# A change to a kernel

A Trainium2 kernel in raw Bass. Each change is traced through the code before it is run; then its result is given, and at the end why.

## The inputs

From the reference program:

~~~python
D_MODEL = 1024
BATCH = 1
SEQ = 512
DEPTH = 2
MLA_HEADS = 8
QK_NOPE_DIM = 64
QK_ROPE_DIM = 32
V_HEAD_DIM = 64
Q_LORA_RANK = 384
KV_LORA_RANK = 256
ROPE_THETA = 10000.0
Q_BLOCK = 128
MLA_WIDTH = MLA_HEADS * V_HEAD_DIM
POOL_WINDOWS = (2, 4, 8, 16)
POOL_GROUP_DIM = 64
POOL_WIDTH = len(POOL_WINDOWS) * POOL_GROUP_DIM
SG_HEADS = 4
SG_HEAD_DIM = 64
SG_WIDTH = SG_HEADS * SG_HEAD_DIM
SG_CHUNK = 128
D_MIX = MLA_WIDTH + POOL_WIDTH + SG_WIDTH
IN_COLS = Q_LORA_RANK + KV_LORA_RANK + QK_ROPE_DIM + POOL_WIDTH + 2 * SG_WIDTH
D_FF = -(-(8 * D_MODEL) // (3 * 256)) * 256
EPS = 1e-6
GRID_W = 64
CTX_LEN = 256
N_EVEN = (DEPTH + 1) // 2
N_ODD = DEPTH // 2
H_A = 4
DK_A = 128
DV_A = 128
H_B = 4
DK_B = 64
DV_B = 128
CONV_W = 3
CHUNK = 32
MIX_W = H_A * DV_A + H_B * DV_B
N_HEADS_C = 8
N_KV_C = 2
GROUP_C = N_HEADS_C // N_KV_C
HEAD_DIM = 128
AXIS_DIM = HEAD_DIM // 2
D_QKV_C = (N_HEADS_C + 2 * N_KV_C) * HEAD_DIM
D_FF_2 = ((8 * D_MODEL // 3 + 255) // 256) * 256
def setup_inputs(seed=0):
    out = dict(first_inputs(seed))
    for name, value in second_inputs(seed + 1).items():
        if name != "x":
            out[name + "_2"] = value
    return out
def setup_inputs(seed=0):
    import zlib
    import numpy as np
    out = dict(_drawn_inputs(seed))
    spreads = {}
    factors = {'q_norm': 8.0,
     'kv_norm': 6.834,
     'norm_g_2': 2.742,
     'hgrn_lb_2': 4.798,
     'ab_out_g_2': 8.0,
     'attn_qk_g_2': 8.0}
    for name, (base, spread) in spreads.items():
        noise = np.random.default_rng([zlib.crc32(name.encode()), seed]).standard_normal(out[name].shape)
        drawn = base * np.exp(spread * noise) if base else spread * noise
        out[name] = __import__('jax').numpy.asarray(drawn.astype(out[name].dtype))
    for name, factor in factors.items():
        out[name] = (out[name] * factor).astype(out[name].dtype)
    return out
~~~

## The kernel

This version passes the check below. Parts that the changes do not touch are left out, as marked.

~~~python
from contextlib import ExitStack, contextmanager
import numpy as np
import concourse.bass as bass
from concourse import mybir
F32 = mybir.dt.float32
F32R = mybir.dt.float32r
I32 = mybir.dt.int32
ALU = mybir.AluOpType
ACT = mybir.ActivationFunctionType
AX = mybir.AxisListType
P = 128
PICKED = 12
SIDE = 16
# ... lines 14 to 17 left out
KD = D // P
# ... lines 19 to 21 left out
NH, NOPE, VD = 8, 64, 64
# ... lines 23 to 28 left out
SLOT = 2048
# ... lines 30 to 134 left out
def build(nc, a, out, scratch, known):
# ... lines 136 to 138 left out
    with ctx:
# ... lines 140 to 158 left out
        hH, hL = keep("hH", [P, KD, T], F32R), keep("hL", [P, KD, T], F32R)
        raw = [keep(f"raw{s}", [P, SLOT]) for s in range(2)]
        WH0 = keep("WH0", [P, SLOT + SIDE], F32R)
        ncol, eps = keep("ncol", [P, 40]), keep("eps", [P, 1])
        WH1 = keep("WH1", [P, SLOT + SIDE], F32R)
        g_mix, g_ffn, g_final, rope_cols = keep("g_mix", [P, DEPTH, KD]), keep("g_ffn", [P, DEPTH, KD]), keep("g_final", [P, KD]), keep("rope_cols", [P, 4])
        WL0 = keep("WL0", [P, SLOT + SIDE], F32R)
        g_q, g_kv, g_pool = keep("g_q", [P, DEPTH, QL // P]), keep("g_kv", [P, DEPTH, KVL // P]), keep("g_pool", [P, DEPTH, 2])
        conv, g_ab = keep("conv", [P, 3, 4]), keep("g_ab", [P, KD])
        WL1 = keep("WL1", [P, SLOT + SIDE], F32R)
        cvec, squared_x, lbs, lbn = keep("cvec", [P, KD, 2]), keep("squared_x", [P, 2, 4]), keep("lbs", [P, 2, HA]), keep("lbn", [P, 2, HA])
        dec = keep("dec", [P, 2, 4])
        WH, WL = (WH0, WH1), (WL0, WL1)
# ... lines 172 to 195 left out
        vtok, _ = lay(end, ("vtok", [P, 4, NH * VD], F32))
        pm, pt0, send = lay(vend, ("pm", [P, 4, T], F32), ("pt0", [P, 4, T], F32))
        pt1, _ = lay(latents, ("pt1", [P, 4, T], F32))
        pt2, _ = lay(latents + size([P, 3, T]) * 2, ("pt2", [P, 4, T], F32))
        pt = (pt0, pt1, pt2)
        prow, vstage = lay(vend, ("prow", [P, 2, T + 2 * PAD], F32))
        pw, pd, vr, _ = lay(vstage, ("pw", [P, 2, T + 2 * PAD], F32), ("pd", [P, 2, T], F32), ("vr", [P, 16], F32))
        vsq, _ = lay(vstage, ("vsq", [P, 4 * SGW], F32))
        qT, kend = lay(send, ("qT", [P, NH, T], F32))
        kT, end1 = lay(kend, ("kT", [P, NH, T], F32))
        posi, posf, posn, _ = lay(send, ("posi", [P, T], I32), ("posf", [P, T], F32), ("posn", [P, T], F32))
        smx, _ = lay(end1, ("smx", [P, 4, 4], F32))
        FH, FL, silu, _ = lay(stage, ("FH", [P, QUARTERS[0], T], F32R), ("FL", [P, QUARTERS[0], T], F32R), ("silu", [P, 2, T], F32))
        w_s, w_sT, w_p, sgrow, _ = lay(stage + 76 * 1024, ("w_s", [P, 4, P], F32), ("w_sT", [P, 4, P], F32),
                                       ("w_p", [P, 2, P], F32), ("sgrow", [P, SGW], F32))
# ... lines 211 to 215 left out
        place_r, _ = lay(lasting2 - size([P, P]) - size([P, 8, P]), ("place_r", [P, 8, P], F32R))
        silu1, _ = lay(arena, ("silu1", [P, 2, T], F32))
        FH1, FL1, ctxend = lay(lasting2, ("FH1", [P, QUARTERS[0], T], F32R), ("FL1", [P, QUARTERS[0], T], F32R))
        cH, cL, ctxT1, _ = lay(lasting2, ("cH", [P, KD, TC], F32R), ("cL", [P, KD, TC], F32R), ("ctxT1", [P, KD, TC], F32))
        ctxin2, _ = lay(lasting2, ("ctxin2", [P, 2, D], F32))
        ctxin, _ = lay(stage + 76 * 1024, ("ctxin", [P, 2, D], F32))
# ... lines 222 to 306 left out
        gained, _ = lay(ctxend + 24 * 1024, ("gained", [P, 4, T], F32))
        ctxT, _ = lay(PT_.part, ("ctxT", [P, KD, TC], F32))
        ra_wk, rb_em, _ = lay(arena, ("ra_wk", [P, T], F32), ("rb_em", [P, T], F32))
# ... lines 310 to 312 left out
        def out_bank(n, k):
            return G[(k + 2) % 4 if n == "t" else k % 4]
# ... lines 315 to 321 left out
        j_qH, _ = lay(j_end, ("j_qH", [P, NH, T], F32R))
        j_kH, c_kH, _ = lay(j_tail, ("j_kH", [P, 2, T], F32R), ("c_kH", [P, 2, TC], F32R))
        c_kL, _ = lay(arena, ("c_kL", [P, 2, TC], F32R))
        j_kL, _ = lay(lasting, ("j_kL", [P, 2, T], F32R))
        j_qL, _ = lay(lasting + size([P, 2, T]) + size([P, 4, 2 * P]), ("j_qL", [P, NH, T], F32R))
# ... lines 327 to 337 left out
        u_more, _ = lay(adaend + size([P, KD, T]), ("u_more", [P, 2, H2], F32))
        u_sum, e = lay(e, ("u_sum", [P, H2], F32))
        assert e <= adaend
        xin, _ = lay(latents, ("xin", [P, 4, D], F32))
        xtok, _ = lay(lasting + 28 * 1024 + SHIFT, ("xtok", [P, 4, D], F32))
        G = [ctx.enter_context(nc.psum_tensor(f"G{i}", [P, 512], F32)) for i in range(4)]
# ... lines 344 to 350 left out
        head_rows, _ = lay(j_tail + size([P, 2, T]) + size([P, 2, TC]), ("head_rows", [P, 2 * P], F32))
# ... lines 352 to 373 left out
        def halves(name):
            return [(f"{name}.{part}{q}", n if part == "gu" else n // 3 * 2 if n == 6 else 2, SLOT if part == "gu" or n == 4 else 2 * n * P)
                    for q, n in enumerate(QUARTERS) for part in ("gu", "dn")]
        def columns_of(p):
            return [(f"{p}.ab", 12, SLOT), (f"{p}.ab12", 1, KD * P), (f"{p}.ab13", 4, SLOT)]
        first, size_of = {}, []
        names = []
        for l in range(DEPTH):
            names += [(f"b{l}.in", 6, SLOT), (f"b{l}.uq", 2, 1536), (f"b{l}.ukv", 1, SLOT), (f"b{l}.o", 4, SLOT)]
# ... lines 383 to 385 left out
        names += [("c.o", 4, SLOT), *columns_of("t"), *halves("c"), ("t.o", 4, SLOT)]
        names += [*halves("t"), ("k.kv", 2, SLOT)]
        names += [("m.qkv", 6, SLOT), ("m.o", 4, SLOT)]
# ... lines 389 to 400 left out
        def come(c, part):
            return 16 * sum(n[part] for n in pieces_of[c % 2:c + 1:2])
        def parts(c):
            return (slice(0, cut_of[c]), slice(cut_of[c], size_of[c]))
        first_tile = [sum(QUARTERS[:q]) for q in range(len(QUARTERS) + 1)]
        first_unit = [sum(QUARTERS[:q]) + KD // 2 * q for q in range(len(QUARTERS))]
        half_of, flush = {}, {}
        most, some = (0, 2, 3, 5, 6, 7, 8), (0, 2, 4, 6, 7, 8)
        for name, places in (("b0", (some, most, most, range(4))), ("t", (range(8),) * 3)):
            for q, slots in enumerate(places):
                for j in slots:
                    half_of[first[f"{name}.gu{q}"] + j] = len(half_of)
            flush[name, len(places) - 1] = (len(half_of) // 2 - 2, 2 if name == "b0" else 4)
        modulations = [(0, b, (0, 1)) for b in range(12)] + [(1, b, (0,)) for b in range(4, 12)] + [(1, b, (0, 1)) for b in range(4)]
        assert len(half_of) == 2 * len(modulations)
        def piece(p):
            return (*modulations[p], (adaw0, adaw1), acc)
        BLOCK = SLOT // 4
        PLAIN = 3
        ORDER = ("a11", "a12", "S2", "S1", "S3", "a22", "S4")
        MADE = ("a11", "a12", "S1", "S3", "S2", "a22", "S4")
        gate_chunk = [first[f"m.gu{q}"] + j for q, count in enumerate(QUARTERS) for j in range(count)]
        seven_from = gate_chunk[PLAIN]
        turn_of, emptied, low_turn = {}, [f"used.{seven_from - 2 + i // 4}" for i in range(8)], {}
        for c in range(seven_from, CHUNKS):
            t = gate_chunk.index(c) if c in gate_chunk else None
            for b in (ORDER if t is not None else range(size_of[c] // BLOCK)):
                turn_of[c, b] = len(emptied)
                emptied.append(f"used.{c}" if t is None else f"m.p{t}.{b}")
            for b in (MADE if t is not None else range(size_of[c] // BLOCK)):
                if b != "S2":
                    low_turn[c, b] = len(low_turn) + 1
        def block_of(buffers, c, b):
            i = turn_of[c, b]
            return buffers[(seven_from + i // 4) % 2][:, SIDE + i % 4 * BLOCK:SIDE + i % 4 * BLOCK + BLOCK]
        RAW_BLOCK = {"a11": 0, "a12": 1, "a21": 2, "a22": 3}
        PAIRED = {"S1": (ht[:, 0, :], sq[:, 0, :]), "S3": (ht[:, 1, :], sq[:, 1, :])}
        def raw_block(c, b):
            i = RAW_BLOCK[b] if b in RAW_BLOCK else b
            return raw[c % 2][:, i * BLOCK:i * BLOCK + BLOCK]
        def block_source(c, b):
            if b in PAIRED:
                return PAIRED[b][gate_chunk.index(c) % 2]
            if b == "S2":
                return S[0]
            return rstd[:, :] if b == "S4" else raw_block(c, b)
        COPIED = {"a21": M[0], "a11": M[1]}
        FIRST, WHOLE, MIDDLE, LAST = G[2], G[3], G[0], G[1]
        def token_sums(i):
# ... lines 450 to 460 stand in the diff
        TURNS = 2 + 2 * DEPTH
        POOLING = 1 + DEPTH
        SIDES = 4 + 1 + 2 + 1
        block = ctx.enter_context(nc.Block())
        passes = {"c": (0, 0, 1), "t": (1, 0, 0), "k": (2, 1, 1), "m": (3, 1, 0)}
        def shift(p, part):
            _, l, v = passes[p]
            return lambda k: mod[:, l, part * KD + k, v:v + 1]
        def gain(p, r):
            return lambda k: mcols[:, passes[p][0], r, k:k + 1]
        UNITS = 4 * HA
        def unit(u):
            h, d, p = u // 4, u // 2 % 2, u % 2
            half = 1 - p if d else p
            return h, d, p, half, slice(half * TC, half * TC + TC)
        HEADS = (NH, NH + 1, *range(NH))
        def step(n, which, z):
            return f"{n}.{which}{z // 2}{z % 2}"
        @block.sync
        def _(sp):
            def load(c, pieces):
                assert len(pieces) == sum(pieces_of[c])
                n = pieces_of[c][0]
                for part, some in enumerate((pieces[:n], pieces[n:])):
                    if c - 2 >= seven_from:
                        if c - 2 in gate_chunk:
                            sp.wait_ge(dve_done, at("dve", f"m.S4.{gate_chunk.index(c - 2)}"))
                            sp.wait_ge(act_done, at("act", f"m.copy.a11.{gate_chunk.index(c - 2)}"))
                            sp.wait_ge(block_low, low_turn[c - 2, ("a12", "a22")[part]])
                        else:
                            sp.wait_ge(block_low, low_turn[c - 2, 1 if part == 0 else size_of[c - 2] // BLOCK - 1])
                    elif c >= 2:
                        sp.wait_ge(weights_lo, 2 * (c - 2) + (1 if part == 0 and cut_of[c] <= cut_of[c - 2] else 2))
                    for dst, src in some:
                        sp.dma_start(dst, src).then_inc(raw_loaded[c % 2][part], 16)
            def columns(c, w, c0, cols=2 * P):
                view = slot(c, KD, cols)(raw)
                src = w[:, bass.ds(c0, cols)].rearrange("(k p) m -> p k m", p=P)
                return [(view[:, 2 * q:2 * q + 2, :], src[:, 2 * q:2 * q + 2, :]) for q in range(4)]
            def modulation(c):
                if c not in half_of:
                    return
                h = half_of[c]
                l, block, _, weights, _ = piece(h // 2)
                if c == first["t.gu0"]:
                    sp.wait_ge(x_added, FRESH_ROWS["t"] + KD)
                if h >= 2:
                    sp.wait_ge(dve_done, at("dve", f"ada.{h - 2}"))
                rows = a["ada_w_2"][l][KD // 2 * P * (h % 2):KD // 2 * P * (h % 2 + 1), block * 4 * P:block * 4 * P + 4 * P]
# ... lines 510 to 514 left out
            def feed_forward(n, w_g, g0, w_u, u0, w_d):
                for q, count in enumerate(QUARTERS):
                    for j in range(count):
                        t = first_tile[q] + j
                        c = first[f"{n}.gu{q}"] + j
                        view = raw[c % 2][:, :].rearrange("p (t k m) -> p t k m", t=2, k=KD)
                        pieces = []
                        for s, (w, at0) in enumerate(((w_g, g0), (w_u, u0))):
                            src = w[:, at0 + t * P:at0 + t * P + P].rearrange("(k p) m -> p k m", p=P)
                            pieces += [(view[:, s, 4 * i:4 * i + 4, :], src[:, 4 * i:4 * i + 4, :]) for i in range(2)]
                        load(c, pieces)
                        modulation(c - 1)
                    for c in range(first[f"{n}.dn{q}"], first[f"{n}.dn{q}"] + (4 if count == 6 else 2)):
                        cols = size_of[c] // count
                        o = (c - first[f"{n}.dn{q}"]) * cols
                        view = slot(c, count, cols)(raw)
                        src = w_d[first_tile[q] * P:first_tile[q + 1] * P, o:o + cols].rearrange("(k p) m -> p k m", p=P)
                        cuts = [count * i // 4 for i in range(5)]
                        load(c, [(view[:, cuts[i]:cuts[i + 1], :], src[:, cuts[i]:cuts[i + 1], :]) for i in range(4)])
# ... lines 534 to 564 left out
            def first_block_weights(l):
# ... lines 566 to 571 left out
                view = raw[(c + 2) % 2][:, :].rearrange("p (t k m) -> p t k m", t=2, k=KD)
                rows = w.rearrange("(k p) m -> p k m", p=P)
                r0 = QL + KVL
                load(c + 2, [(view[:, 0], rows[:, :, r0 - P:r0]), (view[:, 1, :, 0:96], rows[:, :, r0 - 64:r0 + 32]),
                             (view[:, 1, :, 96:112], rows[:, :, r0 + 16:r0 + 32]),
                             (view[:, 1, :, 112:128], rows[:, :, r0:r0 + 16])])
# ... lines 578 to 581 left out
                for n in range(2):
                    c = first[f"b{l}.uq"] + n
                    view = raw[c % 2][:, 0:1536].rearrange("p (k h m) -> p k h m", k=3, h=4)
                    src = a["w_uq"][l].rearrange("(k p) (h m) -> p k h m", p=P, h=NH)[:, :, 4 * n:4 * n + 4, :]
                    load(c, [(view[:, k, :, d:d + m], src[:, k, :, s0:s0 + m])
                             for k in range(3) for d, s0, m in ((0, 0, QK), (96, 80, 16), (112, 64, 16))])
                c = first[f"b{l}.ukv"]
                view = raw[c % 2][:, :].rearrange("p (t k h m) -> p t k h m", t=2, k=2, h=NH)
                src = a["w_ukv"][l].rearrange("(k p) (h t m) -> p t k h m", p=P, h=NH, t=2)
                load(c, [(view[:, t, k], src[:, t, k]) for t in range(2) for k in range(2)])
# ... lines 592 to 596 left out
            def column_weights(p):
# ... lines 598 to 601 left out
                view = slot(c + 12, KD, P)(raw)
                rows = w.rearrange("(k p) m -> p k m", p=P)
                load(c + 12, [(view[:, 4 * q:4 * q + 4, d:d + m], rows[:, 4 * q:4 * q + 4, s0:s0 + m])
# ... lines 605 to 638 left out
        def _(pool):
# ... lines 640 to 663 left out
            def low_parts(c0, c1):
                for c in range(c0, c1):
                    for part, cut in enumerate(parts(c)):
                        pool.wait_ge(weights_hi, 2 * c + part + 1)
                        nc.gpsimd.tensor_tensor(low(c)[:, cut], raw[c % 2][:, cut], high(c)[:, cut].bitcast(F32), ALU.subtract)\
# ... lines 669 to 710 left out
            for k in range(KD):
                pool.wait_ge(dve_done, at("dve", f"m.n2.L{k}"))
                nc.gpsimd.tensor_tensor(b_sum[k // 4][:, k % 4, :], hH[:, k, :].bitcast(F32), hL[:, k, :].bitcast(F32), ALU.add).then_inc(rows_joined, 1)
            low_parts(seven_from - 1, seven_from)
            for c, b in low_turn:
                pool.wait_ge(act_done, at("act", f"m.wH{c}.{b}"))
                nc.gpsimd.tensor_tensor(block_of(WL, c, b), block_source(c, b), block_of(WH, c, b).bitcast(F32), ALU.subtract).then_inc(block_low, 1)
# ... lines 718 to 724 left out
        def _(act):
# ... lines 726 to 728 left out
            def hi(c):
# ... lines 730 to 735 left out
                for part, cut in enumerate(parts(c)):
                    act.wait_ge(raw_loaded[c % 2][part], come(c, part))
                    nc.scalar.activation(high(c)[:, cut], raw[c % 2][:, cut], ACT.Copy).then_inc(weights_hi, 1)
# ... lines 739 to 828 left out
            def block_high(c, b):
# ... lines 830 to 840 left out
                nc.scalar.activation(block_of(WH, c, b), block_source(c, b), ACT.Copy).then_inc(act_done, did("act", f"m.wH{c}.{b}"))
# ... lines 842 to 1460 left out
            def projected(n, y, N, K, after=()):
                c = first[f"{n}.o"]
                for k in range(K):
                    act.wait_ge(pe_done, at("pe", f"{n}.o{k}"))
                    nc.scalar.activation(y[:, k, :], out_bank(n, k)[:, 0:N], ACT.Copy).then_inc(act_done, did("act", f"{n}.y{k}"))
# ... lines 1466 to 1592 left out
        def _(dve):
# ... lines 1594 to 1644 left out
            def parted(k, n, N=T):
# ... lines 1646 to 1648 left out
                V.tensor_tensor(hL[:, k, 0:N], ht[:, k % 2, 0:N], hH[:, k, 0:N].bitcast(F32), ALU.subtract).then_inc(dve_done, did("dve", f"{n}.mL{k}"))
# ... lines 1650 to 1761 left out
            def block_rest(t, b):
                c = gate_chunk[t]
                dve.wait_ge(act_done, at("act", f"m.wH{c}.{b}"))
                V.tensor_tensor(block_of(WL, c, b), block_source(c, b), block_of(WH, c, b).bitcast(F32), ALU.subtract).then_inc(dve_done, did("dve", f"m.wL{c}.{b}"))
# ... lines 1766 to 1841 left out
            def first_mixing(l):
# ... lines 1843 to 1851 left out
                normed(f"{n}.n1", KD, lambda k: xT[:, k, :], lambda k: g_mix[:, l, k:k + 1], hH, hL)
# ... lines 1853 to 1919 left out
                def pooled(k):
# ... lines 1921 to 1924 left out
                    V.scalar_tensor_tensor(hL[:, 4 + k, :], S[k][:, :], g_pool[:, l, k:k + 1], hH[:, 4 + k, :].bitcast(F32), ALU.mult, ALU.subtract)\
# ... lines 1926 to 2022 left out
            def joint_low(q):
# ... lines 2024 to 2026 left out
                V.tensor_tensor(hL[:, h, cut], G[2 * (q % 2) + 1][:, TC:TC + P], hH[:, h, cut].bitcast(F32), ALU.subtract).then_inc(dve_done, did("dve", f"m.oL{q}"))
            def low_out(n, pair):
                dve.wait_ge(act_done, at("act", f"{n}.aH{pair}"))
                V.tensor_tensor(hL[:, pair, :], G[3][:, :], hH[:, pair, :].bitcast(F32), ALU.subtract).then_inc(dve_done, did("dve", f"{n}.aL{pair}"))
# ... lines 2031 to 2040 left out
            def context_columns():
# ... lines 2042 to 2061 left out
                for k, _ in enumerate(norming("b1.n2", KD, lambda k: xT[:, k, :], lambda k: g_ffn[:, 1, k:k + 1], hH, hL)):
# ... lines 2063 to 2082 left out
            def context_recurrence():
# ... lines 2084 to 2209 left out
                low, ss = rstd[:, 0:N], sq[:, 1, N:2 * N]
# ... lines 2211 to 2239 left out
                def out_b(z):
# ... lines 2241 to 2244 left out
                    own(V.tensor_scalar(low, M[0][:, N:2 * N], -1.0, None, ALU.mult), f"{m}.neg")
                    dve.wait_ge(dve_done, here())
                    own(V.tensor_tensor(low, low, S[1][:, N:2 * N], ALU.max), f"{m}.low")
                    dve.wait_ge(dve_done, here())
                    own(V.tensor_tensor(low, low, M[0][:, N:2 * N], ALU.max), f"{m}.low2")
                    dve.wait_ge(dve_done, here())
                    own(V.reciprocal(low, low), f"{m}.inv")
                    dve.wait_ge(dve_done, here())
                    if d == 0:
                        own(V.tensor_tensor(ps.ob[:, h, :], M[0][:, 0:N], low, ALU.mult), f"{m}.o")
                    else:
                        own(V.tensor_tensor(low, M[0][:, 0:N], low, ALU.mult), f"{m}.oo")
                        dve.wait_ge(dve_done, here())
                        own(V.tensor_tensor(ps.ob[:, h, :], ps.ob[:, h, :], low, ALU.add), f"{m}.o")
# ... lines 2259 to 2286 left out
                def rest(k):
                    dve.wait_ge(act_done, at("act", f"c.m.H{k}"))
                    own(V.tensor_tensor(hL[:, k, 0:N], ht[:, k % 2, 0:N], hH[:, k, 0:N].bitcast(F32), ALU.subtract), f"m.L{k}")
# ... lines 2290 to 2306 left out
            normed("b0.n2", KD, lambda k: xT[:, k, :], lambda k: g_ffn[:, 0, k:k + 1], hH, hL)
# ... lines 2308 to 2349 left out
            def fresh_sums(n, x):
                product = five_rows[n][:, 4, :]
                for k in range(KD):
# ... lines 2353 to 2357 left out
                    V.scalar_tensor_tensor(product if k else M[0][:, :], x[:, k, :], gain(n, 1)(k), out_bank(n, k)[:, :], ALU.mult, ALU.mult)\
# ... lines 2359 to 2366 left out
            def fresh_normed(n, y, x):
# ... lines 2368 to 2371 left out
                def rest(k):
                    dve.wait_ge(act_done, at("act", f"{n}.n2.H{k}"))
                    V.scalar_tensor_tensor(hL[:, k, :], scaled_rows(f"{n}.n2", ht, k, T), sh(k), hH[:, k, :].bitcast(F32), ALU.add, ALU.subtract)\
# ... lines 2375 to 2526 left out
            def latent_recurrence():
# ... lines 2528 to 2644 left out
                def sums_b(u):
# ... lines 2646 to 2649 left out
                    own(V.scalar_tensor_tensor(dcol, bank[:, :, P], -1.0, ps.colE[:, 2 * half:2 * half + 2, 32 * d + h], ALU.mult, ALU.max), f"B{u}.low")
# ... lines 2651 to 2694 left out
            def low_head(k):
                gate = PT_.ga[:, k, :] if k < HA else PT_.gb[:, k - HA, :]
                dve.wait_ge(act_done, at("act", f"t.m.H{k}"))
                own(V.tensor_tensor(hL[:, k, :], gate, hH[:, k, :].bitcast(F32), ALU.subtract), f"m.L{k}")
# ... lines 2699 to 2759 left out
            normed("t.n1", KD, lambda k: xT[:, k, :], gain("t", 0), hH, hL, T, shift("t", 0))
# ... lines 2761 to 2770 left out
            normed("m.n1", KD, lambda k: xT[:, k, :], gain("m", 0), hH, hL, T, shift("m", 0))
# ... lines 2772 to 2785 left out
            def head_low(g):
                high, low = in_parts(g)
                dve.wait_ge(act_done, at("act", f"m.gH{g}"))
                dve.wait_ge(dve_done, here())
                V.tensor_tensor(low, turned(g), high.bitcast(F32), ALU.subtract).then_inc(dve_done, did("dve", f"m.gL{g}"))
# ... lines 2791 to 2839 left out
        def _(pe):
# ... lines 2841 to 2847 left out
            def streamed(c, groups, joint=False):
                pe.wait_ge(weights_hi, 2 * c + 2)
                for i, (dst, K, view, X, mark) in enumerate(groups):
                    for k in range(K):
                        xh, xl = X(k)
                        mm(dst, view(high(c), k), xh, start=(k == 0 and not (joint and i)), stop=False)
                        mm(dst, view(high(c), k), xl, start=False, stop=False)
                pe.wait_ge(weights_lo, 2 * c + 2)
                for i, (dst, K, view, X, mark) in enumerate(groups):
                    for k in range(K):
                        last = mm(dst, view(low(c), k), X(k)[0], start=False, stop=(k == K - 1 and not (joint and i == 0)))
# ... lines 2859 to 2881 left out
            def weights_of(c, view):
                return lambda k: (view(high(c), k), view(low(c), k))
# ... lines 2884 to 2989 left out
            def feed_forward(n, N=T, FH=FH, FL=FL, freed=(), between=iter(())):
                X = features(hH, hL, N)
# ... lines 2992 to 2997 left out
                for q, count in enumerate(QUARTERS):
                    for j in range(count):
# ... lines 3000 to 3003 left out
                        if t == 0:
                            chunk(c)
                            opening(f"{n}.n2", KD, [(dst, weights_of(c, view), X, mark) for dst, _, view, _, mark in groups])
# ... lines 3007 to 3040 left out
            def lowered(c, outs, count, X, lows, joint=False):
                part = lambda w, k, cols, o: w[:, k * cols + o:k * cols + o + P]
                pe.wait_ge(weights_hi, 2 * c + 2)
                for ks in (range(count - 2), range(count - 2, count - 1), range(count - 1, count)):
                    if lows and ks[0] >= count - 2:
                        pe.wait_ge(dve_done, at("dve", lows[ks[0] - count]))
                    for i, (dst, cols, o, mark) in enumerate(outs):
                        for k in ks:
                            xh, xl = X(k)
                            mm(dst, part(high(c), k, cols, o), xh, start=(k == 0 and not (joint and i)), stop=False)
                            mm(dst, part(high(c), k, cols, o), xl, start=False, stop=False)
                pe.wait_ge(weights_lo, 2 * c + 2)
                for i, (dst, cols, o, mark) in enumerate(outs):
                    for k in range(count):
                        last = mm(dst, part(low(c), k, cols, o), X(k)[0], start=False, stop=(k == count - 1 and not (joint and i == 0)))
# ... lines 3056 to 3061 left out
            def product(t, b, dst, xh, xl, start=True, stop=True):
# ... lines 3063 to 3065 left out
                for k in range(KD // 2):
                    mm(dst, part(WH, k), xh[:, k, :], start=start and k == 0, stop=False)
                    mm(dst, part(WH, k), xl[:, k, :], start=False, stop=False)
                low_made(c, b)
                for k in range(KD // 2):
                    last = mm(dst, part(WL, k), xh[:, k, :], start=False, stop=stop and k == KD // 2 - 1)
                last.then_inc(pe_done, did("pe", f"m.p{t}.{b}"))
            def seven_tile(t, q, j):
                rows = lambda half, tokens: [x[:, KD // 2 * half:KD // 2 * half + KD // 2, H2 * tokens:H2 * tokens + H2] for x in (hH, hL)]
# ... lines 3075 to 3094 left out
            def seven_down(c, outs, count, lows):
# ... lines 3096 to 3099 left out
                for ks in (range(count - 2), range(count - 2, count - 1), range(count - 1, count)):
                    if lows and ks[0] >= count - 2:
                        pe.wait_ge(dve_done, at("dve", lows[ks[0] - count]))
                    for dst, cols, o, mark in outs:
                        for k in ks:
                            mm(dst, part(WH, k, cols, o), PM.FH[:, k, :], start=(k == 0), stop=False)
                            mm(dst, part(WH, k, cols, o), PM.FL[:, k, :], start=False, stop=False)
                low_made(c, size_of[c] // BLOCK - 1)
                for dst, cols, o, mark in outs:
                    for k in range(count):
                        last = mm(dst, part(WL, k, cols, o), PM.FH[:, k, :], start=False, stop=(k == count - 1))
                    last.then_inc(pe_done, did("pe", mark))
            def seven_feed_forward():
                X = features(hH, hL, T)
# ... lines 3114 to 3118 left out
                for q, count in enumerate(QUARTERS):
                    for j in range(count):
                        t = first_tile[q] + j
                        c = gate_chunk[t]
                        if t < PLAIN:
                            free_banks()
                            groups = [(G[2 * (t % 2) + s][:, :], KD, side(s), X, f"m.{g}{t}") for s, g in enumerate(("gate", "up"))]
                            if t == 0:
                                chunk(c)
                                opening("m.n2", KD, [(dst, weights_of(c, view), X, mark) for dst, _, view, _, mark in groups])
# ... lines 3129 to 3151 left out
            def first_mixing(l):
# ... lines 3153 to 3158 left out
                X = features(hH, hL)
                def project(c, b, bank, name, view=None):
                    three(bank[:, :], KD, weights_of(c, view or blocks(2 * P)(b)), X).then_inc(pe_done, did("pe", f"{n}.{name}"))
# ... lines 3162 to 3189 left out
                for k in range(4):
# ... lines 3191 to 3199 left out
                    three(G[k][:, 0:SGW], KD, lambda q: (hH[:, q, cut], hL[:, q, cut]),
# ... lines 3201 to 3215 left out
                def queries(h0, h1):
                    for h in range(h0, h1):
# ... lines 3218 to 3225 left out
                        view = lambda w, k: w[:, 0:1536].rearrange("p (k h m) -> p k h m", k=3, h=4)[:, k, h % 4, :]
                        three(G[(h + 3) % 4][:, :], 3, weights_of(c, view), features(cqH, cqL)).then_inc(pe_done, did("pe", f"{n}.qh{h}"))
# ... lines 3228 to 3239 left out
                            dst = M[k][64 * g:64 * g + 64, c4 * P:c4 * P + P]
                            last = mm(dst, vg[:, c4, head * 64:head * 64 + 64], w_sT[:, head, :], start=False, stop=(c4 == 3))
                    last.then_inc(pe_done, did("pe", f"{n}.sg{k}"))
                queries(4, NH)
                c = first[f"{n}.ukv"]
                chunk(c)
                ready(f"{n}.nkv", 2)
                heads = lambda w, t, k: w[:, :].rearrange("p (t k m) -> p t k m", t=2, k=2)[:, t, k, :]
                for h in range(4):
                    pe.wait_ge(act_done, at("act", f"{n}.qn{h + 4}"))
                    pe.wait_ge(dve_done, at("dve", f"{n}.q{h + 4}.r"))
                    three(G[(h + 3) % 4][:, :], 2, weights_of(c, lambda w, k: heads(w, 0, k)[:, h * P:h * P + P]), features(ckH, ckL))\
                        .then_inc(pe_done, did("pe", f"{n}.kh{h}"))
                def scores(h, tiles):
                    if tiles[0] == 0:
                        pe.wait_ge(act_done, at("act", f"{n}.kn{h}"))
                        pe.wait_ge(dve_done, at("dve", f"{n}.kr{h}"))
                    for i in tiles:
                        if h:
                            pe.wait_ge(act_done, at("act", f"{n}.exp{4 * h - 4 + i}"))
                        mm(SCORES[i][:, :], qT[:, h, i * P:i * P + P], kT[:, h, :], start=True, stop=True).then_inc(pe_done, did("pe", f"{n}.sc{4 * h + i}"))
                    if h == NH - 1 and tiles[-1] == 3:
                        tally.also("pe", f"{n}.att.scores")
                pe.wait_ge(dve_done, at("dve", f"{n}.mL7"))
                scores(0, range(4))
                def token_values(k):
                    pe.wait_ge(act_done, at("act", f"{n}.kn{(3, 5, 1)[k]}" if k < 3 else f"{n}.vt2"))
                    cut = bass.ds(k * P, P)
                    three(VALUES[k][:, :], 2, lambda q: (ckH[:, q, cut], ckL[:, q, cut]), weights_of(c, lambda w, q: heads(w, 1, q)))\
                        .then_inc(pe_done, did("pe", f"{n}.vt{k}"))
                token_values(0)
                token_values(1)
                for h in range(NH):
                    for tiles in (range(2), range(2, 4)):
                        if h + 1 < NH:
                            scores(h + 1, tiles)
                        if tiles[0] == 0:
                            if h < 2:
                                token_values(2 + h)
                                if h == 1:
                                    tally.also("pe", f"used.{c}")
                            elif h % 2 == 0:
                                values(n, h // 2 - 1, range(2))
                            else:
                                values(n, h // 2 - 1, range(2, 4))
                        for i in tiles:
                            turn_probs(n, 4 * h + i)
            def out_first(n, b, ks):
# ... lines 3288 to 3295 stand in the diff
                c = first[f"{n}.o"] + j
                chunk(c)
                if j == 0:
                    pe.wait_ge(act_done, at("act", f"{n}.ptA{4 * NH - 3}"))
                    out_first(n, 0, (4, 5, 6, 7, 0, 1))
                    pe.wait_ge(act_done, at("act", f"{n}.aH2"))
                    pe.wait_ge(dve_done, at("dve", f"{n}.aL2"))
                    out_first(n, 0, (2,))
                    values(n, 3, range(4))
                    out_first(n, 1, (4, 5, 6, 7, 0, 1, 2))
                    pe.wait_ge(act_done, at("act", f"{n}.aH3"))
                    pe.wait_ge(dve_done, at("dve", f"{n}.aL3"))
                    for b in range(2):
                        out_first(n, b, (NH // 2 - 1,))
                    tally.also("pe", f"used.{c}")
                    return
                for b in range(2):
                    k = 2 * j + b
                    if k >= 4:
                        pe.wait_ge(dve_done, at("dve", f"{n}.x{k - 4}"))
                    three(G[k % 4][:, :], KD, weights_of(c, blocks(2 * P)(b)), features(hH, hL)).then_inc(pe_done, did("pe", f"{n}.o{k}"))
                tally.also("pe", f"used.{c}")
            def turned_context(half, source):
                if half == 0:
                    pe.wait_ge(act_done, at("act", f"b1.exp{4 * NH - 1}"))
                elif half == 2:
                    pe.wait_ge(dve_done, at("dve", f"c.h{KD - 1}"))
                elif half == 3:
                    pe.wait_ge(dve_done, at("dve", f"t.n1.L{KD - 1}"))
                else:
                    pe.wait_ge(act_done, at("act", f"ctx.{2 * half - 1}"))
                for k in range(4):
                    for t in range(TC // P):
                        o = k % 2 * TC + t * P
                        last = nc.tensor.transpose(S[k // 2][:, o:o + P], source[:, t, (4 * half % 8 + k) * P:(4 * half % 8 + k) * P + P], ident[:, :])
                last.then_inc(pe_done, did("pe", f"ctx.{half}"))
            def turn_probs(n, s):
                h, i = divmod(s, 4)
                pe.wait_ge(dve_done, at("dve", f"{n}.pn{s}"))
                if s == 0:
                    pe.wait_ge(act_done, at("act", f"{n}.kn7"))
                elif s in (1, 2):
                    pe.wait_ge(act_done, at("act", f"{n}.vt{i - 1}"))
                else:
                    pe.wait_ge(act_done, at("act", f"{n}.ptA{s - 3 if i == 3 else s - 4 if i else s - 1}"))
                for k in range(4):
                    last = nc.tensor.transpose(turned_bank(i)[:, k * P:k * P + P], pm[:, i, k * P:k * P + P], ident[:, :])
                last.then_inc(pe_done, did("pe", f"{n}.pt{s}"))
# ... lines 3344 to 3370 left out
            def columns(ps, H, L, opened, order, after):
# ... lines 3372 to 3392 left out
                def pair(j, name, reader, j0):
# ... lines 3394 to 3398 left out
                    if j == 0:
                        chunk(c)
                        opening(opened, KD, [(dst, weights_of(c, view), X, mark) for dst, _, view, _, mark in groups])
# ... lines 3402 to 3570 left out
            def context_feed_forward(between):
# ... lines 3572 to 3581 left out
                for q, count in enumerate(QUARTERS):
                    for j in range(count):
# ... lines 3584 to 3588 left out
                        if t == 0:
                            chunk(c)
                            opening("c.n2", KD, [(dst, weights_of(c, view), X, mark) for dst, _, view, _, mark in groups], joint=True)
# ... lines 3592 to 3783 left out
                pe.wait_ge(dve_done, at("dve", "t.down3.6"))
                weights = weights_of(c + 1, lambda w, q: w[:, q * 2 * P:(q + 1) * 2 * P])
                for k in range(TC // P):
                    cut = bass.ds(k * P, P)
                    for q in range(KD):
                        (wh, wl), (xh, xl) = weights(q), (PC.kH[:, q, cut], PC.kL[:, q, cut])
                        for j, (x, y) in enumerate(((xh, wh), (xh, wl), (xl, wh))):
                            last = mm(G[2][:, k * 2 * P:k * 2 * P + 2 * P], x, y, start=(q == 0 and j == 0), stop=(q == KD - 1 and j == 2))
                            if q == KD - 1 and j == 2:
                                last.then_inc(pe_done, did("pe", f"k.v{k}"))
                            if k == 1 and q == KD - 1 and j == 2:
                                tally.also("pe", f"used.{c + 1}")
                            yield
            def fill(products, count):
                for _ in range(count):
                    next(products, None)
            def sums_with_keys():
                products = key_products()
                fill(products, 24)
                pe.wait_ge(dve_done, at("dve", stats_before[0]))
                added_columns("t.y2", KD)
                fill(products, 6)
                pe.wait_ge(dve_done, at("dve", "t.y2.rec"))
                to_all(M[1][:, :], 0).then_inc(pe_done, did("pe", "t.y2.bc"))
                fill(products, 18)
                for k in range(KD):
                    row_sums("m.n1", k)
                    fill(products, 4)
                fill(products, 6)
                row_columns("m.n1")
                fill(products, 6)
                pe.wait_ge(dve_done, at("dve", "m.n1.rec"))
                to_all(M[1][:, :], 0).then_inc(pe_done, did("pe", "m.n1.bc"))
                fill(products, 4)
                stats_before[0] = "m.n1.rec"
            def keys_sum():
                pe.wait_ge(act_done, at("act", "k.nk.sq"))
                for t in range(4):
                    last = mm(M[0][:, t:t + 1], sq[:, 0, t * P:t * P + P], ones[:, 0:1], start=True, stop=True)
                last.then_inc(pe_done, did("pe", "k.nk.sum"))
                stats_before[0] = "k.nk.rec"
            def keys_root():
                pe.wait_ge(dve_done, at("dve", "k.nk.rec"))
                to_all(M[1][:, :], 0).then_inc(pe_done, did("pe", "k.nk.bc"))
            def column_of(bank, col, rows, start, stop):
                for t in range(4):
                    last = mm(bank[:, col + t:col + t + 1], rows[:, t * P:t * P + P], ones[:, 0:1], start=start and t == 0, stop=stop and t == 3)
                return last
# ... lines 3832 to 3839 stand in the diff
                        pe.wait_ge(dve_done, at("dve", f"{n}.y1.cad{KD - 2}"))
                        column_of(M[0], 0, rstd, True, False)
                        column_of(S[1], 4, five_rows[n][:, 2, :], True, False)
                        column_of(S[1], 0, five_rows[n][:, 3, :], False, False)
                last.then_inc(pe_done, did("pe", f"{n}.o{k}"))
            def fresh_columns(n):
                keep_busy(f"{n}.y1", 4)
                pe.wait_ge(act_done, at("act", f"{n}.y1.sq{KD - 1}"))
                column_of(M[0], 0, sq[:, (KD - 1) % 2, :], False, True).then_inc(pe_done, did("pe", f"{n}.y1.sum"))
                pe.wait_ge(dve_done, at("dve", f"{n}.y1.b{KD - 1}"))
                column_of(S[1], 0, five_rows[n][:, 4, :], False, False)
                pe.wait_ge(act_done, at("act", f"{n}.y1.c{KD - 1}"))
                column_of(S[1], 4, five_rows[n][:, (KD - 1) % 2, :], False, True).then_inc(pe_done, did("pe", f"{n}.y1.sums"))
                pe.wait_ge(dve_done, at("dve", f"{n}.y1.rec"))
                to_all(M[1][:, :], 0).then_inc(pe_done, did("pe", f"{n}.y1.bc"))
                keep_busy(f"{n}.n2", 8)
                pe.wait_ge(dve_done, at("dve", f"{n}.n2.rec"))
                to_all(S[0][:, :], 8).then_inc(pe_done, did("pe", f"{n}.n2.bc"))
                for _ in range(10):
                    mm(G[0][:, 0:P], ident[:, :], ident[:, :], start=True, stop=True)
                stats_before[0] = f"{n}.n2.rec"
            def project_out(n, N, after=()):
                c = first[f"{n}.o"]
                if n != "m":
                    chunk(c)
                    opening(f"{n}.m", KD, [(out_bank(n, b)[:, 0:N], weights_of(c, blocks(2 * P)(b)), features(hH, hL, N), f"{n}.o{b}") for b in range(2)])
                    tally.also("pe", f"used.{c}")
                for k in range(2, KD):
                    c = first[f"{n}.o"] + k // 2
                    if k % 2 == 0:
                        chunk(c)
                    if n == "t" and k == 2:
                        pe.wait_ge(dve_done, at("dve", f"c.down3.{KD - 1}"))
                    if k >= 4:
                        pe.wait_ge(act_done, at("act", f"{n}.y{k - 4}"))
                        if n != "c":
                            pe.wait_ge(dve_done, at("dve", f"{n}.y1.b{k - 4}"))
                    if n != "c" and k == KD - 1:
                        last_out(n, c)
                    else:
                        three(out_bank(n, k)[:, 0:N], KD, weights_of(c, blocks(2 * P)(k % 2)), features(hH, hL, N)).then_inc(pe_done, did("pe", f"{n}.o{k}"))
                    if k % 2 == 1:
                        tally.also("pe", f"used.{c}")
                    for at_k, then in after:
                        if at_k == k:
                            then()
            def second_half(ps, between=iter(())):
                n, N = ps.n, ps.N
# ... lines 3888 to 3915 left out
            columns(PT_, hH, hL, "t.n1", (), ((0, lambda: context_again(3)), (2, lambda: feature_sums("c.y1", KD, TC)), (3, lambda: spread_roots("c.y1", TC)),
# ... lines 3917 to 3943 left out
            opening("m.n1", KD, [(G[b][:, :], weights_of(c, blocks(2 * P)(b)), features(hH, hL), f"m.h{HEADS[b]}") for b in range(2)])
# ... lines 3945 to 3948 left out
            for i in range(1, last_pair + 1):
                chunk(c + i)
                for b in range(2):
                    j = 2 * i + b
                    if j >= 4:
                        pe.wait_ge(act_done, at("act", f"m.h{HEADS[j - 4]}"))
                    three(G[j % 4][:, :], KD, weights_of(c + i, blocks(2 * P)(b)), features(hH, hL)).then_inc(pe_done, did("pe", f"m.h{HEADS[j]}"))
                    if b == 0:
                        if i == 1:
                            keys_root()
                        head_sums(i - 1)
                        if i >= 2:
                            swap(i - 2)
                tally.also("pe", f"used.{c + i}")
                head_roots(i - 1)
            head_sums(last_pair)
            chunk(c + 5)
            for k in range(4):
                pe.wait_ge(act_done, at("act", f"m.h{HEADS[6 + k]}"))
                cut = bass.ds(k * P, P)
                three(G[(k + 2) % 4][:, 0:2 * P], KD, lambda q: (hH[:, q, cut], hL[:, q, cut]),
                      weights_of(c + 5, lambda w, q: w[:, q * 2 * P:(q + 1) * 2 * P])).then_inc(pe_done, did("pe", f"m.v{k}"))
                if k == 0:
                    swap(last_pair - 1)
                if k == 1:
                    head_roots(last_pair)
                if k == 2:
                    swap(last_pair)
            tally.also("pe", f"used.{c + 5}")
            steps = 4 * NH
            def joint_turned(q):
                pe.wait_ge(dve_done, at("dve", f"m.pn{q}"))
                if q == 0:
                    pe.wait_ge(act_done, at("act", "m.v3"))
                if q >= 2:
                    pe.wait_ge(dve_done, at("dve", f"m.oL{q - 2}"))
                for k in range(6):
                    bank, o = (G[2 * (q % 2)], k * P) if k < 4 else (G[2 * (q % 2) + 1], (k - 4) * P)
                    last = nc.tensor.transpose(bank[:, o:o + P], j_pm[:, q % 4, k * P:k * P + P], ident[:, :])
                last.then_inc(pe_done, did("pe", f"m.pt{q}"))
            def joint_values(q):
                g = q // 16
                pe.wait_ge(act_done, at("act", f"m.pt{q}"))
                pe.wait_ge(dve_done, at("dve", f"m.pt{q}"))
                for k in range(6):
                    v = vc[:, k, g * P:g * P + P] if k < 2 else j_vl[:, k - 2, g * P:g * P + P]
                    last = mm(G[2 * (q % 2) + 1][:, TC:TC + P], v, j_ptj[:, q % 2, k * P:k * P + P], start=(k == 0), stop=(k == 5))
                last.then_inc(pe_done, did("pe", f"m.pv{q}"))
            def joint_out(b, ks):
# ... lines 3998 to 4005 stand in the diff
                if s < steps:
                    h, i = divmod(s, 4)
                    g = h // 4
                    if s == 0:
                        pe.wait_ge(dve_done, at("dve", f"m.rs{HEADS[NH + 1]}"))
                    if i == 0:
                        pe.wait_ge(dve_done, at("dve", f"m.gL{h}"))
                    if s >= 2:
                        pe.wait_ge(act_done, at("act", f"m.exp{s - 2}"))
                    (qH, qL), (kH, kL), rows = in_parts(h), in_parts(NH + g), bass.ds(i * P, P)
                    of_context, of_latents = JOINT[s % 2][:, 0:TC], JOINT[s % 2][:, TC:TC + T]
                    mm(of_context, qH[:, rows], c_kH[:, g, :], start=True, stop=False)
                    mm(of_context, qH[:, rows], c_kL[:, g, :], start=False, stop=False)
                    mm(of_latents, qH[:, rows], kH, start=True, stop=False)
                    mm(of_latents, qH[:, rows], kL, start=False, stop=False)
                    mm(of_context, qL[:, rows], c_kH[:, g, :], start=False, stop=True)
                    mm(of_latents, qL[:, rows], kH, start=False, stop=True).then_inc(pe_done, did("pe", f"m.sc{s}"))
                if 3 <= s < steps + 1:
                    joint_values(s - 3)
                if s >= 2:
                    joint_turned(s - 2)
            chunk(first["m.o"])
            pe.wait_ge(dve_done, at("dve", f"m.oL{steps - 5}"))
            pe.wait_ge(act_done, at("act", f"m.pt{steps - 2}"))
            joint_out(0, range(KD - 1))
            joint_values(steps - 2)
            joint_values(steps - 1)
            pe.wait_ge(dve_done, at("dve", f"m.oL{steps - 2}"))
            joint_out(1, range(KD - 1))
            pe.wait_ge(dve_done, at("dve", f"m.oL{steps - 1}"))
            for b in range(2):
                joint_out(b, (KD - 1,))
            tally.also("pe", f"used.{first['m.o']}")
            project_out("m", T)
            second_half(PM)
            def turned_out(t, half, ks=range(4)):
                for k in ks:
                    last = nc.tensor.transpose(OUT[t][half][:, k * P:k * P + P], PM.y2[:, 4 * half + k, t * P:t * P + P], ident[:, :])
                if 3 in ks:
                    last.then_inc(pe_done, did("pe", f"out.{t}{half}"))
            pe.wait_ge(act_done, at("act", "m.y2.g5"))
            for t in range(2):
                turned_out(t, 0)
                turned_out(t, 1, range(2))
            turned_out(2, 0)
            added_columns("m.y2", KD)
            pe.wait_ge(dve_done, at("dve", f"m.y2.g{KD - 1}"))
            for t in range(2):
# ... lines 4054 to 4077 left out
    _, known = program(({}, {}))
# ... lines 4079 to 4081 left out
~~~

## The check

Each version is built for the chip and then run in the instruction-level simulator with its race detector on. The run must end, and the outputs must be finite and agree with the reference within bounds. A version can fail by a data race, a semaphore race, a deadlock, NaN or inf, wrong values, a read of memory that it has not written, or a refusal by the build. The simulator fills memory that was never written with NaN and refuses most reads of bytes that still belong to an earlier tile.

## Change 1, to the kernel above

~~~diff
--- before.py
+++ after.py
@@ -450,11 +450,10 @@
             return b_sum[i // 2][:, :, i % 2 * H2:i % 2 * H2 + H2]
         def down_chunks(q):
             return range(first[f"m.dn{q}"], first[f"m.dn{q}"] + (4 if QUARTERS[q] == 6 else 2))
-        beside = {first[name] + i for name, n, _ in names if name[0] in "ck" for i in range(n)}
         def high(c):
-            return WH[c % 2][:, SIDE:SIDE + SLOT] if c in beside else WH[c % 2][:, 0:SLOT]
+            return WH[c % 2][:, SIDE:SIDE + SLOT]
         def low(c):
-            return WL[c % 2][:, SIDE:SIDE + SLOT] if c in beside else WL[c % 2][:, 0:SLOT]
+            return WL[c % 2][:, SIDE:SIDE + SLOT]
         def slot(c, k, cols):
             return lambda t: t[c % 2][:, 0:k * cols].rearrange("p (k m) -> p k m", k=k)
         CONSTS = DEPTH + 1 + 2 + 5 * DEPTH + 6 + 3 + 3
@@ -3288,8 +3287,8 @@
                 view = blocks(2 * P)(b)
                 c = first[f"{n}.o"]
                 for k in ks:
-                    for j, (x, y) in enumerate(((WH, hH), (WH, hL), (WL, hH))):
-                        last = mm(G[b][:, :], view(x[c % 2], k), y[:, k, :], start=(k == NH // 2 and j == 0), stop=(k == NH // 2 - 1 and j == 2))
+                    for j, (x, y) in enumerate(((high(c), hH), (high(c), hL), (low(c), hH))):
+                        last = mm(G[b][:, :], view(x, k), y[:, k, :], start=(k == NH // 2 and j == 0), stop=(k == NH // 2 - 1 and j == 2))
                 if NH // 2 - 1 in ks:
                     last.then_inc(pe_done, did("pe", f"{n}.o{b}"))
             def out_pair(n, j):
@@ -3832,8 +3831,8 @@
             def last_out(n, c):
                 k, view = KD - 1, blocks(2 * P)(1)
                 for q in range(KD):
-                    for j, (x, y) in enumerate(((WH, hH), (WH, hL), (WL, hH))):
-                        last = mm(out_bank(n, k)[:, :], view(x[c % 2], q), y[:, q, :], start=(q == 0 and j == 0), stop=(q == KD - 1 and j == 2))
+                    for j, (x, y) in enumerate(((high(c), hH), (high(c), hL), (low(c), hH))):
+                        last = mm(out_bank(n, k)[:, :], view(x, q), y[:, q, :], start=(q == 0 and j == 0), stop=(q == KD - 1 and j == 2))
                     if q == KD - 2:
                         if stats_before[0]:
                             pe.wait_ge(dve_done, at("dve", stats_before[0]))
@@ -3998,8 +3997,8 @@
                 co = first["m.o"]
                 view = blocks(2 * P)(b)
                 for k in ks:
-                    for j, (x, y) in enumerate(((WH, hH), (WH, hL), (WL, hH))):
-                        last = mm(G[b][:, :], view(x[co % 2], k), y[:, k, :], start=(k == 0 and j == 0), stop=(k == KD - 1 and j == 2))
+                    for j, (x, y) in enumerate(((high(co), hH), (high(co), hL), (low(co), hH))):
+                        last = mm(G[b][:, :], view(x, k), y[:, k, :], start=(k == 0 and j == 0), stop=(k == KD - 1 and j == 2))
                 if KD - 1 in ks:
                     last.then_inc(pe_done, did("pe", f"m.o{b}"))
             for s in range(steps + 2):
~~~

### Trace

1. The diff, hunk by hunk.
   - Hunk 1 deletes `beside` and makes `high(c)` and `low(c)` always return `[:, SIDE:SIDE + SLOT]` of `WH[c % 2]` and `WL[c % 2]`. Before, only chunks whose names begin with "c" or "k" had that window, and the rest had `[:, 0:SLOT]`. It touches the four F32R weight buffers WH0, WH1, WL0 and WL1.
   - Hunk 2 (`out_first`, banks G[b], b = 0 and 1) replaces `x[c % 2]` over `WH`/`WL` with `high(c)`/`low(c)` passed straight to `view`.
   - Hunk 3 (`last_out`, bank `out_bank(n, 7)`) does the same.
   - Hunk 4 (`joint_out`, chunk `co`, banks G[0] and G[1]) does the same.
   - No semaphore, count, bank or allocation is altered.

2. Hunk 1, bounds. Each buffer is `keep("WH0", [P, SLOT + SIDE], F32R)`, so 2048 + 16 = 2064 columns. The new window is columns 16 to 2063, which ends exactly at the buffer's end. The start moves by 16 * 4 = 64 bytes, a multiple of the 4-byte element, as the Trainium skill's SBUF page requires for an operand start. The buffers do not grow. This closes on the declaration.

3. Hunk 1, who writes the new window. The Activation queue runs `nc.scalar.activation(high(c)[:, cut], raw[c % 2][:, cut], ACT.Copy)`, and Pool runs `tensor_tensor(low(c)[:, cut], raw[c % 2][:, cut], high(c)[:, cut].bitcast(F32), ALU.subtract)`. Both take their destination from the changed functions, so writers move with readers. The source `raw` stays at 0, and `slot(c, k, cols)` on the printed lines is applied only to `raw`, which has 2048 columns and no side. `parts(c)` is `slice(0, cut_of[c])` and `slice(cut_of[c], size_of[c])`, relative to the 2048-wide view. For a full chunk the last column written is 16 + 2047 = 2063, and for a `uq` chunk (1536) it is 1551. The element-wise pairing of raw column j with window column j is kept.

4. Readers through the functions. `weights_of(c, view)` gives `view(high(c), k), view(low(c), k)`, and `streamed` and `lowered` likewise call `high(c)` and `low(c)`. The views are relative: `w[:, k * cols + o:k * cols + o + P]`, `w[:, 0:1536].rearrange(...)`, and for `ukv` `w[:, :].rearrange("p (t k m) -> ...", t=2, k=2)` over exactly 2048 columns, because the window is still 2048 wide. No printed view carries an absolute buffer column.

5. Hunks 2 to 4: does any tuple access remain that reads at column 0?
   - `out_first`: `c = first[f"{n}.o"]`, n = b0 or b1. Formerly column k * 256 + b * 128 of the buffer, now of the window. The first matmul at k = 4 keeps `start=True`, a middle one such as k = 7 or 0 has neither flag, and the last is k = 3 with j = 2, `stop=True`. The pairs are high with hH, high with hL, low with hH, as before.
   - `last_out`: c comes from `project_out`, which is `first[f"{n}.o"] + 3` for k = 7. It runs only where `n != "c"`, so the old column-0 read suited t and m and now has to move; the hunk moves it. q = 0 starts and q = 7 stops.
   - `joint_out`: `co = first["m.o"]`; k = 0 to 6 first, then 7. `project_out("m")` skips the opening pair and reads k = 2 to 6 through `weights_of`; k = 7 goes to `last_out`. The base is the same.
   - `blocks` is on a left-out line. `weights_of(c, blocks(2 * P)(b))` already hands it the 2048-wide AP, so the argument type in the three hunks is one that the helper is given elsewhere.

6. The remaining uses of the tuples `WH` and `WL`: `block_of(WH, c, b)` and `block_of(WL, c, b)`, which slice `SIDE + i % 4 * BLOCK`, plus `part(WH, k)` and `part(WL, k)` in `product` and `part(WH, k, cols, o)` and `part(WL, k, cols, o)` in `seven_down`. The two `part` definitions are left out. A block has 512 columns and a gate chunk takes seven blocks, so a down chunk can start anywhere in the ring. The printed writers for these chunks, `m.wH{c}.{b}`, write through `block_of`, which the diff does not alter, so these readers keep their bytes whatever their definition.

7. Could the handover to the block ring break? `seven_from = gate_chunk[3]`, and the last chunks held in windows are `seven_from - 2` and `seven_from - 1`. The first eight entries of `emptied` are `used.{seven_from - 2 + i // 4}`: i = 0 to 3 go to buffer `seven_from % 2` at columns 16, 528, 1040 and 1552 and are freed by `used.{seven_from - 2}`; i = 4 to 7 go to the other buffer and are freed by `used.{seven_from - 1}`. Those names stand for the whole chunk. The old m chunks lay at 0 to 2047, and the new ones coincide with the four blocks, 16 to 2063. Every overlapping byte is covered by the same whole-chunk mark. `low_parts(seven_from - 1, seven_from)` runs on Pool before the `low_turn` loop and now reads the same shifted window.

8. Reuse between ordinary chunks. Chunk c and chunk c - 2 share a buffer. A b, t or m chunk could sit at 0 beside a c or k chunk at 16, overlapping in 2032 columns; now they coincide. The waits of `hi(c)` on lines 730 to 735 are left out. The read side is printed: `streamed` waits `weights_hi` 2c + 2 and `weights_lo` 2c + 2, and `used.{c}` is marked after the last product. If a reuse wait were by part, the old mixed bases would have had the harder case, a shift of 16 across the cut; equal bases make part p of c meet the part p of c - 2 (up to differing cuts). No count in these waits depends on the base.

9. Does something else live in the 16 columns? Two cases need testing. Columns 0 to 15: no chunk writes them any longer, so data kept there is only safer, and no printed line reads them after the three hunks. Columns 2048 to 2063: b, t and plain m chunks left them alone, and the full ones now write them. No printed line names `SLOT:SLOT + SIDE` of these buffers, and full c and k chunks and every m block already write them in between. A user of that tail on a left-out line cannot be excluded, but nothing printed points to one.

10. PE operands. The stationary slices remain 128 contiguous F32R columns, the moving features are untouched (where the weights are the moving operand, as in `token_values`, they shift with the window), and in `ones` or transposes nothing changes. The banks, the start and stop flags and the marks `o{b}` and `o{k}` are textually the same, so accumulation and bank reuse stay as they were.

11. Weighing. The riskiest accesses are the direct reads in `out_first`, `last_out` and `joint_out`: any left at column 0 would have read 16 columns off and given wrong values or NaN. All three now go through `high` and `low`, the same functions the Activation and Pool writers use, and the block ring's own base was `SIDE` already. What remains open is an unprinted use of a buffer's tail or of column 0. The forecast is that the version passes.

Verdict before the run: it passes the check (chance of passing: 90 in 100).

### Result

The version passed the check. It also gave the right result on a Trainium2 chip.

## Why change 1 passed

A near version read memory that it had not written, or went out of bounds:

~~~text
RuntimeError: Attempt to read data for sbuf tensor WH1_57 (id: 14) accessed memory that's partially uninitialized
~~~

From that version to this one:

~~~diff
--- before.py
+++ after.py
@@ -3288,6 +3288,6 @@
                 c = first[f"{n}.o"]
                 for k in ks:
-                    for j, (x, y) in enumerate(((WH, hH), (WH, hL), (WL, hH))):
-                        last = mm(G[b][:, :], view(x[c % 2], k), y[:, k, :], start=(k == NH // 2 and j == 0), stop=(k == NH // 2 - 1 and j == 2))
+                    for j, (x, y) in enumerate(((high(c), hH), (high(c), hL), (low(c), hH))):
+                        last = mm(G[b][:, :], view(x, k), y[:, k, :], start=(k == NH // 2 and j == 0), stop=(k == NH // 2 - 1 and j == 2))
                 if NH // 2 - 1 in ks:
                     last.then_inc(pe_done, did("pe", f"{n}.o{b}"))
@@ -3832,6 +3832,6 @@
                 k, view = KD - 1, blocks(2 * P)(1)
                 for q in range(KD):
-                    for j, (x, y) in enumerate(((WH, hH), (WH, hL), (WL, hH))):
-                        last = mm(out_bank(n, k)[:, :], view(x[c % 2], q), y[:, q, :], start=(q == 0 and j == 0), stop=(q == KD - 1 and j == 2))
+                    for j, (x, y) in enumerate(((high(c), hH), (high(c), hL), (low(c), hH))):
+                        last = mm(out_bank(n, k)[:, :], view(x, q), y[:, q, :], start=(q == 0 and j == 0), stop=(q == KD - 1 and j == 2))
                     if q == KD - 2:
                         if stats_before[0]:
@@ -3998,6 +3998,6 @@
                 view = blocks(2 * P)(b)
                 for k in ks:
-                    for j, (x, y) in enumerate(((WH, hH), (WH, hL), (WL, hH))):
-                        last = mm(G[b][:, :], view(x[co % 2], k), y[:, k, :], start=(k == 0 and j == 0), stop=(k == KD - 1 and j == 2))
+                    for j, (x, y) in enumerate(((high(co), hH), (high(co), hL), (low(co), hH))):
+                        last = mm(G[b][:, :], view(x, k), y[:, k, :], start=(k == 0 and j == 0), stop=(k == KD - 1 and j == 2))
                 if KD - 1 in ks:
                     last.then_inc(pe_done, did("pe", f"m.o{b}"))
~~~

Change 1 moves the window of every chunk whose name does not begin with "c" or "k" from column 0 to column `SIDE` = 16. The Activation and Pool writers move at once, because both write through `high(c)` and `low(c)`. The easiest break is three matmul loops that indexed the tuples `WH` and `WL` directly. They now take `high(c)`/`low(c)` (or `co`), so readers and writers share one base.

The near version kept `view(x[c % 2], k)` on the bare buffer. Counting `names` in order, `b0.o` follows 6 + 2 + 1 chunks, so its first chunk is 9, odd, in WH1. Likely the failing read is `out_first` with b = 0, k = 0: `blocks` is not printed, but the block would start at column 0, and no chunk had by then written columns 0 to 15. That fits "WH1_57" and "partially uninitialized". The message names no line.

`last_out` uses block 1, so it would likely read written but shifted columns; not run alone. `joint_out` reads block 0 too; not run.

In the kernel before the change, `beside` left the b, t and m chunks at `0:SLOT`, so bare reads matched. The rule comes from the code (one base for writer and reader) and the message. The window ends at 2064 columns, the buffer's width.

The trace in hindsight. The forecast was right. Step 5 decided it: it found all three bare-tuple readers moved with the writers. Steps 2, 3, 7 and 8 recount correctly: 64 bytes, last columns 2063 and 1551, ring starts 16, 528, 1040 and 1552, overlap 2032.

Step 11 is false in one phrase, "given wrong values or NaN": the near version stopped first on a read of partly unwritten WH1. Step 9's doubt about an unprinted user of columns 0 to 15 or the tail is settled in the simulator by the pass, and the chip's result was right. Step 9 overstates in saying that "every m block" writes columns 2048 to 2063: a block has 512 columns, so those that start at 16, 528 and 1040 end at column 1551 at the latest, and only the one that starts at 1552 reaches the tail. Steps 5 and 6 rested on left-out lines, `blocks` and `part`; step 8 left the reuse wait of `hi(c)` unseen.

To carry over. When a change moves the window that accessor functions return, search for every reader that slices the underlying buffer directly and, where its bytes are written through those functions, check that its base moved too. Here a stale base of 0 reached 16 columns that no writer fills any more.
